# A change to a kernel

A Trainium2 kernel in Tile. Each change is traced through the code before it is run; then its result is given, and at the end why.

## The inputs

From the reference program:

~~~python
D_MODEL = 1024
BATCH = 1
SEQ = 512
DEPTH = 1
CTX_LEN = 256
GRID_W = 64
CHUNK = 64
EPS = 1e-6
GLA_HEADS = 4
GLA_DK = D_MODEL // 2
GLA_DV = D_MODEL
GLA_DK_HEAD = GLA_DK // GLA_HEADS
GLA_DV_HEAD = GLA_DV // GLA_HEADS
GLA_RANK = 16
GLA_TAU = 16.0
MLSTM_HEADS = 4
MLSTM_DK = D_MODEL // 2
MLSTM_DV = D_MODEL
MLSTM_DK_HEAD = MLSTM_DK // MLSTM_HEADS
MLSTM_DV_HEAD = MLSTM_DV // MLSTM_HEADS
MLSTM_CONV = 3
D_FF = -(-8 * D_MODEL // (3 * 256)) * 256
IN_SIZES = (GLA_DK, GLA_DK, GLA_DV, GLA_DV, 2 * GLA_RANK,
            MLSTM_DK, MLSTM_DK, MLSTM_DV, MLSTM_DV, 4 * MLSTM_HEADS,
            2 * D_MODEL)
N_IN = sum(IN_SIZES)
kernel_name = 'hybrid_gla_mlstm_prefix_dit_block'
_first_inputs = setup_inputs
_narrow_inputs = setup_inputs
~~~

The reference program's inputs, by name, type and shape:

~~~text
x: float32 [1, 512, 1024]
c: float32 [1, 1024]
ctx: float32 [1, 256, 1024]
c_ctx: float32 [1024]
w_ada: float32 [1, 1024, 6144]
b_ada: float32 [1, 6144]
norm1_g: float32 [1, 1024]
w_in: float32 [1, 1024, 8240]
gla_w_up: float32 [1, 2, 16, 512]
gla_b_dec: float32 [1, 2, 512]
gla_norm_g: float32 [1, 1024]
mlstm_conv_w: float32 [1, 3, 1024]
mlstm_conv_b: float32 [1, 1024]
mlstm_b_gate: float32 [1, 4, 4]
mlstm_norm_g: float32 [1, 1024]
w_br_gla: float32 [1, 1024, 1024]
w_br_mlstm: float32 [1, 1024, 1024]
w_out: float32 [1, 1024, 1024]
norm2_g: float32 [1, 1024]
w_ffn_in: float32 [1, 1024, 5632]
w_ffn_out: float32 [1, 2816, 1024]
final_g: float32 [1024]
~~~

## The kernel

This version passes the check below. Parts that the changes do not touch are left out, as marked.

~~~python
from contextlib import ExitStack
import numpy as np
import concourse.bass as bass
import concourse.tile as tile
from concourse import mybir
from concourse._compat import with_exitstack
F32 = mybir.dt.float32
F32R = mybir.dt.float32r
I32 = mybir.dt.int32
AF = mybir.ActivationFunctionType
ALU = mybir.AluOpType
PSUM = bass.MemoryType.PSUM
P = 128
D = 1024
SEQ = 512
CTX = 256
TOK = CTX + SEQ
NK = D // P
GRID_W = 64
ROWS = SEQ // GRID_W
CH = 128
NCH = TOK // CH
H = 4
DKH = 128
DVH = 256
TAU = 16.0
NFF = 22
EPS = 1e-6
BIG = 1e30
QSCALE = DKH ** -0.5
BLK = 1032
NRAW, NHI, NLO = 3, 4, 4
R_P3 = 0.6
W2A, W2B, M2 = 3, 2, (4, 1, 1, 0)
LOADS = """
    a10 a11 a30 c1 a12 c0 a13 a33 a32 a31 a20 w0 a21 a01 w1 x0 a22 x1 x2 a00 x3 a23 a02 a03
"""
WHOLE = "00 02 03 10 11 12 13 21 22 30 31 32"
ORDER = """
# ... lines 40 to 45 left out
TCARGS = dict(schedule_with_timeline_sim=True)
EW = NCH * (CH + 1)
V_BADA = 0
V_N1 = 48
V_N2 = 56
V_FIN = 64
V_GN = 72
V_MN = 80
V_CW = 88
V_CB = 112
V_BDEC = 120
V_BI = 128
V_BF = 129
NV = 130
@with_exitstack
def block_kernel(ctx: ExitStack, tc: tile.TileContext, a, out):
    nc = tc.nc
    vec, act, pool, pe, sync = nc.vector, nc.scalar, nc.gpsimd, nc.tensor, nc.sync
    cst = ctx.enter_context(tc.tile_pool(name="cst", bufs=1))
    wp = ctx.enter_context(tc.tile_pool(name="wp", bufs=1))
    bp = ctx.enter_context(tc.tile_pool(name="bp", bufs=1))
    sp = ctx.enter_context(tc.tile_pool(name="sp", bufs=1))
    pp = ctx.enter_context(tc.tile_pool(name="pp", bufs=1, space=PSUM))
    def blk(name, dt=F32):
        return bp.tile([P, BLK], dt, name=name, tag="blk", bufs=29)
    def mid(name):
        return bp.tile([P, EW], F32, name=name, tag="mid", bufs=8)
    def tmp(name, dt=F32):
        return bp.tile([P, 516], dt, name=name, tag="tmp", bufs=7)
    def psm(name):
        return pp.tile([P, 512], F32, name=name, tag="mm", bufs=4)
    def psx(name):
        return pp.tile([P, 512], F32, name=name, tag="mx", bufs=4)
    def small(name, n, bufs=2):
        return sp.tile([P, n], F32, name=name, tag=name, bufs=bufs)
    def vc(i, n=1):
        return vcol[:, i:i + n]
    def interleave(main, fill, rate=1.0):
        due, more = 0.0, True
        for _ in main:
            due += rate
            while more and due >= 1.0:
                due -= 1.0
                more = next(fill, StopIteration) is not StopIteration
        drain(fill)
    def chain(*gens):
        for g in gens:
            yield from g
    def drain(*gens):
        for g in gens:
            for _ in g:
                pass
    ones = cst.tile([P, P], F32, name="ones")
# ... lines 99 to 101 left out
    cc = cst.tile([P, NK, 2], F32, name="cc")
# ... lines 103 to 106 left out
    for n in LOADS.split():
# ... lines 108 to 112 left out
        elif n[0] == "w":
            raw = wp.tile([P, NK, P], F32, name="wraw", tag="wraw", bufs=NRAW)
# ... lines 115 to 121 left out
    vcol = cst.tile([P, NV], F32, name="vcol")
    act.dma_start(vcol, a["vec"])
    ident = cst.tile([P, P], F32, name="ident")
# ... lines 125 to 129 left out
    sel = cst.tile([P, 8], F32R, name="sel")
    def xk(k):
        return xb[k // 2][:, (k % 2) * 512:(k % 2) * 512 + 512]
    def ck(k):
        return cb[k // 4][:, (k % 4) * 256:(k % 4) * 256 + 256]
    silc = cst.tile([P, NK, 4], F32, name="silc")
# ... lines 136 to 138 left out
    epsc = cst.tile([P, 1], F32, name="epsc")
    vec.memset(epsc, EPS)
    halfd = cst.tile([P, P], F32, name="halfd")
    vec.memset(halfd, -0.5 / D)
    def rsqrt(v, n, nm):
        y = small("rs_y" + nm, n)
        t = small("rs_t" + nm, n)
        vec.tensor_scalar(y.bitcast(I32), v.bitcast(I32), 1, None, op0=ALU.logical_shift_right)
        vec.tensor_scalar(y.bitcast(I32), y.bitcast(I32), -1, 0x5F3759DF, op0=ALU.mult, op1=ALU.add)
        for _ in range(3):
            vec.tensor_tensor(t, y, y, op=ALU.mult)
            vec.scalar_tensor_tensor(t, t, -0.5, v, op0=ALU.mult, op1=ALU.mult)
            vec.scalar_tensor_tensor(y, t, 1.5, y, op0=ALU.add, op1=ALU.mult)
        return y
    def sumsq_step(acc, ap, k, eng=vec):
        sq = tmp("sq")[:, :ap.shape[1]] if k else acc
        act.activation(sq, ap, AF.Square)
        if k:
            eng.tensor_tensor(acc, acc, sq, op=ALU.add)
    def part_sum(*parts):
        ps = psx("st")[:, :parts[0].shape[1]]
        for i, t in enumerate(parts):
            pe.matmul(ps, lhsT=halfd, rhs=t, start=i == 0, stop=i == len(parts) - 1)
        return ps
    def inv_seed(y, ps):
        act.activation(y, ps, AF.Abs_reciprocal_sqrt, scale=-2.0, bias=epsc)
    def inv_newton(y, ps):
        t = tmp("rn")[:, :y.shape[1]]
        vec.scalar_tensor_tensor(t, ps, -0.5 * EPS, y, op0=ALU.add, op1=ALU.mult)
        vec.tensor_tensor(t, t, y, op=ALU.mult)
        vec.scalar_tensor_tensor(y, t, 1.5, y, op0=ALU.add, op1=ALU.mult)
    def inv_rms(ps):
        y = tmp("ry")[:, :ps.shape[1]]
        inv_seed(y, ps)
        inv_newton(y, ps)
        return y
    def split(hi, lo, src):
        act.copy(hi, src)
        vec.tensor_tensor(lo, src, hi.bitcast(F32), op=ALU.subtract)
    def wload(src, shape=(P, NK, P)):
        raw = wp.tile(list(shape), F32, name="wraw", tag="wraw", bufs=NRAW)
        sync.dma_start(raw[:, :src.shape[1]], src)
        return raw, src.shape[1]
    def wsplit(raw, n):
        hi = wp.tile(list(raw.shape), F32R, name="whi", tag="whi", bufs=NHI)
        lo = wp.tile(list(raw.shape), F32R, name="wlo", tag="wlo", bufs=NLO)
        split(hi[:, :n], lo[:, :n], raw[:, :n])
        return hi, lo
    def wtile(src, shape=(P, NK, P)):
        return wsplit(*wload(src, shape))
    def wtile_blk(src):
        def v3(name, dt):
            return blk(name, dt)[:, :1024].rearrange("p (k c) -> p k c", c=src.shape[2])
        raw = v3("wraw", F32)
        sync.dma_start(raw, src)
        hi, lo = v3("whb", F32R), v3("wlb", F32R)
        split(hi, lo, raw)
        return hi, lo
    def mm3(ps, wh, wl, xh, xl, first, last):
        pe.matmul(ps, lhsT=wh, rhs=xh, start=first, stop=False)
        pe.matmul(ps, lhsT=wh, rhs=xl, start=False, stop=False)
        pe.matmul(ps, lhsT=wl, rhs=xh, start=False, stop=last)
    s4 = cst.tile([P, NK, 2, 2], F32, name="s4")
    scr = cst.tile([P, NK, 4], F32R, name="scr")
# ... lines 203 to 208 left out
    def uh(k, s=slice(0, 512)):
        return ub[k][:, s]
    def ul(k, s=slice(0, 512)):
        return ub[k][:, slice(s.start + 512, s.stop + 512)]
    def uch(k, s=slice(0, 256)):
        o = (k % 2) * 512
        return ucb[k // 2][:, slice(o + s.start, o + s.stop)]
    def ucl(k, s=slice(0, 256)):
        o = (k % 2) * 512 + 256
        return ucb[k // 2][:, slice(o + s.start, o + s.stop)]
    ps_lr, ps_lrc = psm("ps_lr"), psm("ps_lrc")
    ps_k0, ps_k0c = psm("ps_k0"), psm("ps_k0c")
    lrg = [wp.tile([P, NK, P], F32R, name="whi", tag="whi", bufs=NHI),
           wp.tile([P, NK, P], F32R, name="wlo", tag="wlo", bufs=NLO)]
    gk0 = [wp.tile([P, NK, P], F32R, name="whi", tag="whi", bufs=NHI),
           wp.tile([P, NK, P], F32R, name="wlo", tag="wlo", bufs=NLO)]
    st_ = {}
    lats, ctxs = ([st[1] for st in map(str, ORDER.split()) if st[0] == c and st[1:].isdigit()] for c in "gh")
    def mod_args(op, k):
        if op[0] == "u":
            return uh(k), ul(k), xk(k), bcx, s4[:, k, 1, 0:1], s4[:, k, 0, 0:1]
        return uch(k), ucl(k), ck(k), bcc, s4[:, k, 1, 1:2], s4[:, k, 0, 1:2]
    def g0(ps1, ps2, n, h, l, k, f, e):
        mm3(ps1[:96, :n], lrg[0][:, k, :96], lrg[1][:, k, :96], h, l, f, e)
        mm3(ps2[:, :n], gk0[0][:, k, :], gk0[1][:, k, :], h, l, f, e)
    def step(name):
# ... lines 235 to 267 left out
        elif op == "H":
            g, c = divmod(i, 10)
            hi = [bp.tile([P, EW], F32R, name="ahi", tag="mid", bufs=8)[:, :512] for _ in range(2)]
# ... lines 271 to 273 left out
        elif op == "L":
# ... lines 275 to 277 left out
            lo = wp.tile([P, NK, P], F32R, name="alo", tag=tag, bufs=n).rearrange("p k c -> p (k c)")
# ... lines 279 to 302 left out
        elif op == "S":
            pt = st_.pop(f"T{i}")
            for q in range(2):
                vec.tensor_tensor(s4[:, 2 * i:2 * i + 2, q, :],
                                  pt[:, 4 * q:4 * q + 4].rearrange("p (k n) -> p k n", k=2),
                                  vc(V_BADA + 8 * q + 2 * i, 2).unsqueeze(2).to_broadcast([P, 2, 2]), op=ALU.add)
            vec.scalar_tensor_tensor(s4[:, 2 * i:2 * i + 2, 1, :], s4[:, 2 * i:2 * i + 2, 1, :], 1.0,
                                     vc(V_N1 + 2 * i, 2).unsqueeze(2).to_broadcast([P, 2, 2]),
                                     op0=ALU.add, op1=ALU.mult)
        elif op in ("ut", "ct"):
# ... lines 313 to 315 left out
        elif op in ("uh", "ch"):
            hi, lo, src, bc, scale, shift = mod_args(op, i)
            act.activation(hi, st_[f"{op[0]}t{i}"], AF.Identity, bias=shift)
        elif op in ("ul", "cl"):
            hi, lo, src, bc, scale, shift = mod_args(op, i)
# ... lines 321 to 333 left out
    rmask = cst.tile([P, EW], F32, name="rmask")
    sync.dma_start(rmask, a["rmask"])
    act.copy(sel, selw)
    def proj(w, ps, lat=True):
        for k in range(NK):
            if lat:
                mm3(ps, w[0][:, k, :], w[1][:, k, :], uh(k), ul(k), k == 0, k == NK - 1)
            else:
                mm3(ps[:, :256], w[0][:, k, :], w[1][:, k, :], uch(k), ucl(k), k == 0, k == NK - 1)
    def v_loads(wsrc, gq):
        return [wtile(wsrc[gq, i], (P, 2, 512)) for i in range(4)]
    def v_alloc(aug, nm):
        w_ = 257 if aug else 256
        vb = [blk(f"v{nm}{i}") for i in range(3)]
        return [vb[c // 2][:, (c % 2) * 2 * w_:(c % 2 + 1) * 2 * w_].rearrange("p (h d) -> p h d", d=w_)
                for c in range(NCH)]
# ... lines 350 to 395 left out
    e64 = cst.tile([P, 8, NCH], F32, name="e64")
    gl = cst.tile([P, 8, NCH], F32, name="gl")
    et, qd, kd = {}, {}, {}
    def gla_decay(h):
# ... lines 400 to 404 left out
        for dh in dhs:
            e = mid(f"E{dh}")
            ev = e.rearrange("p (c t) -> p c t", t=CH + 1)
            et[dh] = (e, ev)
            bcol = vc(V_BDEC + dh)
            for t, c0, c1 in tzv[dh]:
                n = (c1 - c0) * CH
# ... lines 412 to 471 left out
    def cbc(ap, n=NCH):
        return ap.unsqueeze(2).to_broadcast([ap.shape[0], n, CH])
    def row(dh):
        return (dh // 4) * 32 + dh
    CHAIN = ((0, 1, 2, 3, 4, 5), (1, 0, 5, 4, 3, 2))
    rrb = blk("rrb", F32R)
    gcol = cst.tile([P, NCH, 8], F32, name="gcol")
    wkc = cst.tile([P, NCH, 8], F32, name="wkc")
    emq = cst.tile([P, 4, 8], F32, name="emq")
    decb = cst.tile([P, 8, NCH], F32, name="decb")
    mcb = cst.tile([P, 8, NCH], F32, name="mcb")
    c6 = cst.tile([64, 6, NCH], F32, name="c6")
    def rev(ap):
        return ap[:, ::-1]
    def mlstm_rows():
        R = slice(0, 64)
# ... lines 488 to 526 left out
        vec.tensor_tensor(gla, gm, mc, op=ALU.max)
        vec.tensor_tensor(dec, mc, gla, op=ALU.subtract)
        vec.tensor_tensor(gv, gv, cbc(mc), op=ALU.max)
# ... lines 530 to 546 left out
        def rows8(pv, o):
            for d in range(2):
                yield pv[:, :, o + 36 * d:o + 36 * d + 4], slice(4 * d, 4 * d + 4)
# ... lines 550 to 573 left out
    def head_norm(ssq, op, nm):
        v = small("hv", 8)
        vec.tensor_scalar(v, ssq, 1.0 / DVH, EPS, op0=ALU.mult, op1=ALU.add)
        r = rsqrt(v, 8, "h")
        for i in range(8):
            o = op[i // 4][:, (i % 4) * DVH:(i % 4 + 1) * DVH]
            vec.tensor_scalar(o, o, r[:, i:i + 1], None, op0=ALU.mult)
    def gla_mix(h0, gv, go):
        hs_ = (h0, h0 + 1)
        am, T = {}, {}
        for h in hs_:
            a2 = blk(f"a2_{h}")
            for d in range(2):
# ... lines 587 to 593 left out
                s3 = s.rearrange("p (c t) -> p c t", t=CH)
                pool.affine_select(s3, s3, [[0, 4], [sgn, CH]], ALU.is_ge, 0.0, base=0, channel_multiplier=-sgn)
                vec.tensor_tensor(qd[dh], qd[dh], cbc(gl[:, dh, 1 + d:5 + d], 4), op=ALU.mult)
            am[h] = a2[:, 0:512]
# ... lines 598 to 627 left out
        for t in range(4):
# ... lines 629 to 636 left out
            for x in range(2):
                jk = tmp("jk")[:, :DVH]
                act.activation(jk, og[:, x * DVH:(x + 1) * DVH], AF.Square, accum_out=ssq[:, 2 * t + x:2 * t + x + 1])
            yield
        head_norm(ssq, go, "g")
        yield
    mq, mk = {}, {}
    def conv(pads, n, j, dst, scale):
        w = [vc(V_CW + i * 8 + j) for i in range(3)]
        t = tmp("cvt")[:, :n]
        vec.tensor_scalar(t, pads[:, 1:n + 1], w[1], vc(V_CB + j), op0=ALU.mult, op1=ALU.add)
        vec.scalar_tensor_tensor(t, pads[:, 0:n], w[0], t, op0=ALU.mult, op1=ALU.add)
        vec.scalar_tensor_tensor(t, pads[:, 2:n + 2], w[2], t, op0=ALU.mult, op1=ALU.add)
        act.activation(dst, t, AF.Sigmoid)
        vec.scalar_tensor_tensor(dst, t, scale, dst, op0=ALU.mult, op1=ALU.mult)
    def pad_copy(ps, n):
        pd = tmp("pd")
        vec.tensor_scalar(pd[:, 0:n + 2:n + 1], ps[:, 0:2], 0.0, 0.0, op0=ALU.min, op1=ALU.max)
        act.copy(pd[:, 1:n + 1], ps[:, :n])
        return pd
    def mlstm_qk(h):
        mk[h] = mid(f"mk{h}")[:, :TOK]
        w = wtile(a["wmqk"][4 + h])
        ps = psm("ps_mk")
        proj(w, ps)
        conv(pad_copy(ps, 512), 512, 4 + h, mk[h][:, CTX:TOK], QSCALE)
        yield
        ps = psm("ps_mkc")
        proj(w, ps, False)
        conv(pad_copy(ps, 256), 256, 4 + h, mk[h][:, 0:CTX], QSCALE)
        yield
        if h % 2 == 0:
            mq["b"] = blk(f"mq{h}")
        mq[h] = mq["b"][:, (h % 2) * 512:(h % 2) * 512 + 512]
        w = wtile(a["wmqk"][h])
        ps = psm("ps_mq")
        proj(w, ps)
        conv(pad_copy(ps, 512), 512, h, mq[h], 1.0)
        yield
    def mlstm_mix(h0, mv, mo):
        hs_ = (h0, h0 + 1)
        pm, qs = {}, {}
        for h in hs_:
            pss = psx("ps_S")
            for t in range(4):
                pe.matmul(pss[:, t * CH:(t + 1) * CH], lhsT=mk[h][:, CTX + t * CH:CTX + (t + 1) * CH],
                          rhs=mq[h][:, t * CH:(t + 1) * CH], start=True, stop=True)
            pmb = blk(f"pm{h}")
            qsb = blk(f"qs{h}")
            for d in range(2):
                dh = d * 4 + h
                one = sel[:, dh:dh + 1].to_broadcast([P, P])
                psd = psx("ps_D")
                pe.matmul(psd, lhsT=one, rhs=rrb[:, :SEQ], start=True, stop=True)
                pm[dh] = pmb[:, d * 512:(d + 1) * 512]
                qs[dh] = qsb[:, d * 512:(d + 1) * 512]
                for t in range(4):
                    s = slice(t * CH, (t + 1) * CH)
                    vec.tensor_scalar(pm[dh][:, s], psd[:, s], gcol[:, 2 + t, dh:dh + 1], 0.0, op0=ALU.add, op1=ALU.min)
                act.activation(pm[dh], pm[dh], AF.Exp)
                sgn = 1 if d == 0 else -1
                p3_ = pm[dh].rearrange("p (c t) -> p c t", t=CH)
                pool.affine_select(p3_, p3_, [[0, 4], [sgn, CH]], ALU.is_ge, 0.0, base=0, channel_multiplier=-sgn)
                for t in range(4):
                    s = slice(t * CH, (t + 1) * CH)
                    act.activation(qs[dh][:, s], psd[:, s], AF.Exp, bias=mcb[:, dh, 2 + t:3 + t])
                vec.tensor_tensor(pm[dh], pss, pm[dh], op=ALU.mult)
                vec.tensor_tensor(qs[dh], qs[dh], mq[h], op=ALU.mult)
                yield
        kw = {}
        def keys(cs, dirs):
            ps = psx("ps_mkT")
            for x in range(4):
                h, c = h0 + x // 2, cs[x % 2]
                pe.transpose(ps[:, x * P:(x + 1) * P], mk[h][:, c * CH:(c + 1) * CH], ident)
            for dd in dirs:
                t = tmp("kw")
                for x in range(2):
                    d = dd if dd is not None else x
                    dst = t[:, :512].rearrange("p (h c t) -> p h c t", h=2, t=P)[:, :, x]
                    src = ps.rearrange("p (h c t) -> p h c t", h=2, t=P)[:, :, x]
                    wk = wkc[:, cs[x], 4 * d + h0:4 * d + h0 + 2]
                    vec.tensor_tensor(dst, src, wk.unsqueeze(2).to_broadcast([P, 2, P]), op=ALU.mult)
                    for h in hs_:
                        o = (h - h0) * 256 + x * P
                        kw[(4 * d + h, cs[x])] = t[:, o:o + P]
        ssq = small("ssq", 8)
        prev, seen = {}, set()
        for i in range(5):
            if i == 0:
                keys((0, 1), (0, 1))
            elif i == 2:
                keys((2, 5), (None,))
            elif i == 3:
                keys((3, 4), (0, 1))
            cn = [mid(f"cn{h}_{i}") for h in hs_]
            for x in range(4):
                h, d = h0 + x // 2, x % 2
                dh, c = 4 * d + h, CHAIN[d][i]
                ps = psx("ps_mU")
                pe.matmul(ps[:, :257], lhsT=kw[(dh, c)], rhs=mv[c][:, h - h0, :], start=True, stop=True)
                cur = cn[x // 2][:, d * 257:d * 257 + 257]
                if i == 0:
                    act.copy(cur, ps[:, :257])
                else:
                    vec.scalar_tensor_tensor(cur, prev[dh], decb[:, dh, c:c + 1], ps[:, :257],
                                             op0=ALU.mult, op1=ALU.add)
                prev[dh] = cur
            yield
            if i == 0:
                continue
            for x in range(4):
                h, d = h0 + x // 2, x % 2
                dh, t = 4 * d + h, CHAIN[d][i + 1] - 2
                s = slice(t * CH, (t + 1) * CH)
                ps = psx("ps_h")
                pe.matmul(ps[:, :257], lhsT=pm[dh][:, s], rhs=mv[2 + t][:, h - h0, :], start=True, stop=False)
                pe.matmul(ps[:, :257], lhsT=qs[dh][:, s], rhs=prev[dh], start=False, stop=True)
                dn = small("dn", 2, 4)
                vec.scalar_tensor_tensor(dn[:, 0:1], ps[:, 256:257], -1.0, emq[:, t, dh:dh + 1],
                                         op0=ALU.mult, op1=ALU.max)
                vec.tensor_tensor(dn[:, 0:1], ps[:, 256:257], dn[:, 0:1], op=ALU.max)
                vec.reciprocal(dn[:, 1:2], dn[:, 0:1])
                o = (t % 2) * 512 + (h - h0) * DVH
                o = mo[t // 2][:, o:o + DVH]
                if (h, t) not in seen:
                    seen.add((h, t))
                    act.activation(o, ps[:, :DVH], AF.Copy, scale=dn[:, 1:2])
                else:
                    vec.scalar_tensor_tensor(o, ps[:, :DVH], dn[:, 1:2], o, op0=ALU.mult, op1=ALU.add)
                    jk = tmp("jk")[:, :DVH]
                    q_ = 2 * t + h - h0
                    act.activation(jk, o, AF.Square, accum_out=ssq[:, q_:q_ + 1])
            yield
        head_norm(ssq, mo, "m")
        yield
    def rowmaj(ap):
        return ap.rearrange("p (c r) -> p r c", r=ROWS)
    def r3(ap):
        return ap.rearrange("p (r c) -> p r c", c=GRID_W)
    def gate(wsrc, func, dst, perm):
        w = wtile(wsrc)
        ps = psm("ps_g")
        proj(w, ps)
        if perm:
            act.activation(r3(dst), rowmaj(ps), func)
        else:
            act.activation(dst, ps, func)
    def halves(n, nm):
        bl_ = [blk(f"{nm}{i}") for i in range((n + 1) // 2)]
        return [bl_[i // 2][:, (i % 2) * 512:(i % 2) * 512 + 512] for i in range(n)]
    def to_feat(o_pairs, gate_, v0, nm):
        ys = []
        drain(feat_gen(o_pairs, gate_, v0, nm, ys))
        return ys
    def feat_gen(o_pairs, gate_, v0, nm, ys):
        for j in range(8):
            ps = psx("ps_t" + nm)
            for t in range(4):
                o = (t % 2) * 512 + (j % 4) * P
                pe.transpose(ps[:, t * P:(t + 1) * P], o_pairs[j // 4][t // 2][:, o:o + P], ident)
            y = tmp("yf")[:, :512]
            vec.scalar_tensor_tensor(y, ps, vc(v0 + j), gate_[j], op0=ALU.mult, op1=ALU.mult)
            yb_ = blk(f"y{nm}{j}", F32R)
            split(yb_[:, 0:512], yb_[:, 512:1024], y)
            ys.append((yb_[:, 0:512], yb_[:, 512:1024]))
            yield
    ws = v_loads(a["wgv"], 0)
    gv = v_alloc(False, "g0")
    interleave(chain(gla_decay(0), gate_rows(), gla_decay(1)),
               v_proj(ws, gv, False, lambda: gq.update({0: wtile_blk(a["wgq"][0])})))
    drain(gla_qk(0), gla_qk(1))
    go = [[blk(f"go{p_}{i}") for i in range(2)] for p_ in range(1)]
    interleave(gla_mix(0, gv, go[0]), chain(gla_decay(2), gla_qk(2), gla_decay(3), gla_qk(3)))
    ws = v_loads(a["wgv"], 1)
    gv = v_alloc(False, "g1")
    go.append([])
    vp, rows, mix = v_proj(ws, gv, False), mlstm_rows(), gla_mix(2, gv, go[1])
    for _ in range(NCH - 1):
        next(vp)
        next(rows, None)
    for _ in range(2):
        next(mix)
    drain(vp, rows)
    ucm = []
    for k in range(NK):
        t = blk(f"ucm{k}", F32R)
        for i, cp in enumerate((act.copy if k % 3 else vec.tensor_copy, vec.tensor_copy)):
            s = slice(512 * i, 512 * i + 512)
            cp(t[:, s].rearrange("p (c r) -> p c r", r=ROWS),
               ub[k][:, s].bitcast(F32).rearrange("p (r c) -> p c r", c=GRID_W))
        ucm.append(t)
    ub[:] = ucm
    go[1] += [blk(f"go1{i}") for i in range(2)]
    interleave(mix, chain(mlstm_qk(0), mlstm_qk(1)))
    ws = v_loads(a["wmv"], 0)
    mv = v_alloc(True, "m0")
    drain(v_proj(ws, mv, True))
    mo = [[blk(f"mo0{i}") for i in range(2)]]
    interleave(mlstm_mix(0, mv, mo[0]), chain(mlstm_qk(2), mlstm_qk(3)))
    ws = v_loads(a["wmv"], 1)
    mv = v_alloc(True, "m1")
    drain(v_proj(ws, mv, True))
    mo.append([blk(f"mo1{i}") for i in range(2)])
    p3 = halves(8, "p3_")
    def p3_gen():
        for j in range(8):
            gate(a["wp3"][j], AF.Silu, p3[j], True)
            yield
    interleave(mlstm_mix(2, mv, mo[1]), p3_gen(), R_P3)
    yg = to_feat(go, p3, V_GN, "g")
    crow = blk("crow")[:, :D]
    sync.dma_start(crow, a["crow"].partition_broadcast(P))
    act.activation(crow, crow, AF.Silu)
    ada = cst.tile([P, 32], F32, name="ada")
    def ada_rows():
        for j in range(32):
            wr = blk("wr")[:, :D]
            sync.dma_start(wr, a["wada_b"][:, j, :])
            pool.tensor_tensor(wr, wr, crow, op=ALU.mult)
            act.activation(wr, wr, AF.Identity, accum_out=ada[:, j:j + 1])
            yield
    def mm_tile(w, ps, ys, s=slice(0, 512)):
        for k in range(NK):
            mm3(ps, w[0][:, k, :], w[1][:, k, :], ys[k][0][:, s], ys[k][1][:, s], k == 0, k == NK - 1)
    ya = halves(8, "ya_")
    def branch_a():
        for j in range(8):
            gate(a["wp10"][j], AF.Sigmoid, ya[j], True)
            w = wtile(a["wbg"][j])
            ps = psm("ps_br")
            mm_tile(w, ps, yg)
            vec.tensor_tensor(ya[j], ps, ya[j], op=ALU.mult)
            yield
    def prod(ps, w, x, first):
        if len(x) == 2:
            x = [[z[:, k * 256:k * 256 + 256] for z in x] for k in range(4)]
        for k in range(4):
            c = slice(k * P, k * P + P)
            for i, (y, z) in enumerate(((0, 0), (0, 1), (1, 0))):
                pe.matmul(ps[:, :256], lhsT=w[y][:, c], rhs=x[k][z], start=first and k + i == 0,
                          stop=k == 3 and i == 2, skip_group_check=not first)
    def flat(t):
        return t.rearrange("p k c -> p (k c)")
    class Pair:
        def __init__(self, src, j):
            self.j = j
            self.raw = [flat(wload(src[2 * j + i])[0]) for i in range(2)]
            self.b11, self.b21 = self.raw[0][:, :512], self.raw[0][:, 512:]
            self.b12, self.b22 = self.raw[1][:, :512], self.raw[1][:, 512:]
            self.g = {}
        def sums(self):
            self.t21, self.t34 = blk("t21")[:, :1024], blk("t34")[:, :1024]
            self.t2, self.t1 = self.t21[:, :512], self.t21[:, 512:]
            self.t3, self.t4 = self.t34[:, :512], self.t34[:, 512:]
        def t(self, n):
            o, p_, q_ = {1: (self.t1, self.b11, self.b12), 2: (self.t2, self.t1, self.b22),
                         3: (self.t3, self.b12, self.b22), 4: (self.t4, self.t2, self.b21)}[n]
            vec.tensor_tensor(o, p_, q_, op=ALU.add)
        def hi(self, n, early=False):
            if n == 4:
                g4 = blk("g4", F32R)
                h, l, src = (g4[:, :512],), (g4[:, 512:1024],), (self.b22,)
            elif early:
                src = {1: lambda: (self.b11, self.b21), 2: lambda: (self.t2, self.t1)}[n]()
                h, l = ([bp.tile([P, EW], F32R, name=f"e{n}", tag="mid", bufs=8)[:, :512] for _ in range(2)]
                        for _ in range(2))
            else:
                src = ({1: lambda: self.raw[0], 2: lambda: self.t21, 3: lambda: self.t34}[n](),)
                h = (flat(wp.tile([P, NK, P], F32R, name=f"g{n}h", tag="whi", bufs=NHI)),)
                l = (flat(wp.tile([P, NK, P], F32R, name=f"g{n}l", tag="wlo", bufs=NLO)),)
            self.g[n] = (h, l, src)
            for x, y in zip(h, src):
                act.copy(x, y)
        def lo(self, n):
            for h, l, src in zip(*self.g[n]):
                vec.tensor_tensor(l, src, h.bitcast(F32), op=ALU.subtract)
        def half(self, n, i=0):
            if len(self.g[n][0]) > 1 or n == 4:
                return self.g[n][0][i], self.g[n][1][i]
            return self.g[n][0][0][:, 512 * i:512 * i + 512], self.g[n][1][0][:, 512 * i:512 * i + 512]
    MAN = {mybir.EngineType.PE, mybir.EngineType.DVE, mybir.EngineType.Activation}
    A, B = slice(0, 256), slice(256, 512)
    gs = {}
    su = {}
    def s_gen():
        def part(k, s):
            return ub[k][:, :1024].bitcast(F32).rearrange("p (h t) -> p h t", h=2)[:, :, s]
        units = []
        for i in range(8):
            t = bp.tile([P, EW], F32R, name="su", tag="mid", bufs=8)
            units += [t[:, 256 * n:256 * n + 256] for n in range(3)]
        f, f3 = blk("sf")[:, :1024], blk("sf3")[:, :1024]
        gs[3] = f3
        def diff(o, x, y):
            d = tmp("sd")[:, :512].rearrange("p (h t) -> p h t", h=2)
            vec.tensor_tensor(d, x, y, op=ALU.subtract)
            vec.tensor_tensor(o, d[:, 0], d[:, 1], op=ALU.add)
        def halve(n):
            su[n] = [(units.pop(0), units.pop(0)) for _ in range(4)]
            for k in range(4):
                act.copy(su[n][k][0], f[:, 256 * k:256 * k + 256])
                vec.tensor_tensor(su[n][k][1], f[:, 256 * k:256 * k + 256], su[n][k][0].bitcast(F32), op=ALU.subtract)
        for k in range(4):
            diff(f[:, 256 * k:256 * k + 256], part(k, B), part(k + 4, B))
            yield
        halve(1)
        yield
        for k in range(4):
            diff(f3[:, 256 * k:256 * k + 256], part(k, A), part(k, B))
            yield
        for n, o, op in ((2, 0, ALU.subtract), (5, 4, ALU.add)):
            for k in range(4):
                for h in range(2):
                    c = f[:, 256 * k:256 * k + 256]
                    vec.tensor_tensor(c, c, part(k + o, A)[:, h], op=op)
                yield
            halve(n)
            yield
    def s3_split():
        su[3] = [(ub[k][:, 256:512], ub[k][:, 768:1024]) for k in range(4)]
        for k in range(4):
            c = gs[3][:, 256 * k:256 * k + 256]
            act.copy(su[3][k][0], c)
            vec.tensor_tensor(su[3][k][1], c, su[3][k][0].bitcast(F32), op=ALU.subtract)
    def gate_slot(w, nx, late, o0, o1):
        U11, U12, U22 = ([(ub[k][:, s], ub[k][:, slice(s.start + 512, s.stop + 512)]) for k in range(k0, k0 + 4)]
                         for k0, s in ((0, A), (4, A), (4, B)))
        X, Y, Z = psm("ps_X"), psm("ps_Y"), psx("ps_Z")
        e1, e2, cc = tmp("e1"), tmp("e2"), tmp("cc")
        p1, u2, q5, u3 = e1[:, :256], e1[:, 256:512], e2[:, :256], e2[:, 256:512]
        prod(X, w.half(1), U11, True)
        late()
        act.copy(p1, X[:, :256])
        if nx:
            nx.sums()
            nx.t(1)
            nx.t(3)
            nx.t(2)
            nx.hi(1)
            nx.t(4)
        prod(Y, w.half(1, 1), U12, True)
        vec.tensor_tensor(p1, Y[:, :256], p1, op=ALU.add)
        if nx:
            nx.lo(1)
            nx.hi(2)
        prod(X, w.half(2), su[2], False)
        act.copy(u2, X[:, :256])
        act.activation(o0[:, A], p1, AF.Sigmoid)
        if nx:
            nx.hi(4)
            nx.lo(2)
        prod(Z, w.half(2, 1), su[1], True)
        act.copy(q5, Z[:, :256])
        if nx:
            nx.hi(3)
            nx.lo(4)
        prod(X, w.half(3), su[3], False)
        act.copy(u3, X[:, :256])
        if nx:
            nx.lo(3)
        vec.tensor_tensor(cc[:, B], q5, u3, op=ALU.subtract)
        prod(Z, w.half(4), su[5], False)
        vec.tensor_tensor(cc[:, A], Z[:, :256], u2, op=ALU.subtract)
        prod(X, w.half(3, 1), U22, False)
        def end():
            act.activation(o0[:, B], X[:, :256], AF.Sigmoid)
            act.activation(o1, cc[:, :512], AF.Sigmoid)
        return end
    interleave(branch_a(), chain(ada_rows(), s_gen()), 6.5)
    vec.tensor_tensor(ada, ada, vc(V_BADA + 16, 32), op=ALU.add)
    g1c, sh2c, sc2c, g2c = (ada[:, 8 * i:8 * i + 8] for i in range(4))
    a2c = cst.tile([P, 8], F32, name="a2c")
    vec.scalar_tensor_tensor(a2c, sc2c, 1.0, vc(V_N2, 8), op0=ALU.add, op1=ALU.mult)
    p8, pbs, ym = [], [], []
    feat = feat_gen(mo, p8, V_MN, "m", ym)
    s3_split()
    w = Pair(a["wp8"], 0)
    w.sums()
    for n in (1, 3, 2, 4):
        w.t(n)
    for n in (1, 2, 3, 4):
        w.hi(n)
        w.lo(n)
    with tc.manual_schedule(engines=MAN):
        late = lambda: None
        for j in range(8):
            t = blk(f"gt{j}")
            o = [t[:, 0:512], t[:, 512:1024]]
            (p8 if j < 4 else pbs).extend(o)
            nx = None
            if j < 7:
                nx = Pair(a["wp8"], j + 1) if j < 3 else Pair(a["wp10"], j + 1)
            late = gate_slot(w, nx, late, *o)
            if 4 < j < 7:
                next(feat)
                next(feat)
            w = nx
        late()
    drain(feat)
    yb = []
    for j in range(8):
        pb = pbs[j]
        w = wtile(a["wbm"][j])
        ps = psm("ps_br")
        mm_tile(w, ps, ym)
        vec.tensor_tensor(pb, ps, pb, op=ALU.mult)
        y = tmp("yf")[:, :512]
        vec.tensor_tensor(r3(y), rowmaj(pb), r3(ya[j]), op=ALU.add)
        t = blk(f"yb{j}", F32R)
        split(t[:, 0:512], t[:, 512:1024], y)
        yb.append((t[:, 0:512], t[:, 512:1024]))
    x1, x1t = [], []
    for i in range(4):
        t = blk(f"x1_{i}")
        x1t.append(t)
        sync.dma_start(t[:, :1024], a["x"][:, 2 * i:2 * i + 2, :])
        x1 += [t[:, 0:512], t[:, 512:1024]]
    def resid(ps, j, s, gcol_):
        vec.scalar_tensor_tensor(x1[j][:, s], ps, gcol_[:, j:j + 1], x1[j][:, s], op0=ALU.mult, op1=ALU.add)
    ww = [wtile_blk(a["wo"][j]) for j in range(4, 8)]
    for j in range(4):
        w = wtile(a["wo"][j])
        ps = psm("ps_wo")
        mm_tile(w, ps, yb)
        resid(ps, j, slice(0, 512), g1c)
    wff = [wtile(a["wfi"][i]) for i in range(4)]
    hf = []
    def h_alloc(j):
        if j < 14:
            if j % 2 == 0:
                st_["hb"] = blk(f"hf{j}")
            hf.append(st_["hb"][:, (j % 2) * 512:(j % 2) * 512 + 512])
        else:
            hf.append(mid(f"hf{j}")[:, :512])
    def wo_half(j, s, acc, k0=0, k1=NK, ps=None):
        ps = ps if ps is not None else psm("ps_wo")
        for k in range(k0, k1):
            mm3(ps[:, :256], ww[j - 4][0][:, k, :], ww[j - 4][1][:, k, :], yb[k][0][:, s], yb[k][1][:, s],
                k == 0, k == NK - 1)
        if k1 == NK:
            resid(ps[:, :256], j, s, g1c)
            sq = tmp("sq")[:, :256]
            act.activation(sq, x1[j][:, s], AF.Square)
            if j < 7:
                vec.tensor_tensor(acc, acc, sq, op=ALU.add)
            return sq
        return ps
    uf, a_hi, a_lo = [], [], []
    def mod2(h, bc):
        s = (A, B)[h]
        due = []
        def lo():
            i_, c_ = due.pop(0)
            vec.tensor_tensor(a_lo[i_][:, c_], uf[i_][:, c_], a_hi[i_][:, c_].bitcast(F32), op=ALU.subtract)
        for k in range(NK):
            i, c = 2 * h + k // 4, slice((k % 4) * 256, (k % 4) * 256 + 256)
            if k % 4 == 0:
                uf.append(blk(f"uf{i}"))
                a_hi.append(blk(f"ah{i}", F32R))
                a_lo.append(blk(f"al{i}", F32R))
            vec.scalar_tensor_tensor(uf[i][:, c], x1[k][:, s], a2c[:, k:k + 1], bc, op0=ALU.mult, op1=ALU.mult)
            act.activation(uf[i][:, c], uf[i][:, c], AF.Identity, bias=sh2c[:, k:k + 1])
            if k in (4, 6):
                lo()
            if k % 2:
                c = slice((k % 4 - 1) * 256, (k % 4 + 1) * 256)
                act.copy(a_hi[i][:, c], uf[i][:, c])
                due.append((i, c))
            yield
        lo()
        lo()
        yield
    def steps(g, n):
        for _ in range(n):
            next(g, None)
    def ff_k(pss, ts, k, h):
        i, c = 2 * h + k // 4, slice((k % 4) * 256, (k % 4) * 256 + 256)
        for ps, w in zip(pss, ts):
            mm3(ps[:, :256], w[0][:, k, :], w[1][:, k, :], a_hi[i][:, c], a_lo[i][:, c], k == 0, k == NK - 1)
    def swiglu_half(pa, pb, j, s):
        sl = tmp("sl")[:, s]
        act.activation(sl, pa, AF.Silu)
        vec.tensor_tensor(hf[j][:, s], sl, pb, op=ALU.mult)
    sb = {}
    def s_sum(n):
        a11, a12, a21, a22 = (u[:, :1024] for u in uf)
        o, p_, q_, op = {1: (a22, a21, a22, ALU.subtract), 3: (a21, a11, a21, ALU.subtract),
                         2: (a11, a22, a11, ALU.subtract), 5: (a12, a12, a11, ALU.add)}[n]
        vec.tensor_tensor(o, p_, q_, op=op)
        sb[n] = (o, blk(f"s{n}h", F32R)[:, :1024], blk(f"s{n}l", F32R)[:, :1024])
    def s_hi(n):
        act.copy(sb[n][1], sb[n][0])
    def s_lo(n):
        vec.tensor_tensor(sb[n][2], sb[n][0], sb[n][1].bitcast(F32), op=ALU.subtract)
    def pair_slot(w, nx, late, first=False):
        j = w.j
        h_alloc(j)
        X, Y, Z = psm("ps_X"), psm("ps_Y"), psx("ps_Z")
        e1, e2, sl, cc = tmp("e1"), tmp("e2"), tmp("sl"), tmp("cc")
        p1, u2, q5, u3 = e1[:, :256], e1[:, 256:512], e2[:, :256], e2[:, 256:512]
        prod(X, w.half(1), A11, True)
        if not first:
            late()
        act.copy(p1, X[:, :256])
        if nx:
            nx.sums()
            nx.t(1)
            nx.t(3)
            nx.t(2)
            if not first:
                nx.hi(1)
            nx.t(4)
        prod(Y, w.half(1, 1), A12, True)
        vec.tensor_tensor(p1, Y[:, :256], p1, op=ALU.add)
        if nx and not first:
            nx.lo(1)
            nx.hi(2)
        prod(X, w.half(2), sb[2][1:], False)
        act.copy(u2, X[:, :256])
        if not first:
            act.activation(sl[:, A], p1, AF.Silu)
        if nx and not first:
            nx.hi(4)
            nx.lo(2)
        prod(Z, w.half(2, 1), sb[1][1:], True)
        act.copy(q5, Z[:, :256])
        if nx and not first:
            nx.hi(3)
            nx.lo(4)
        prod(X, w.half(3), sb[3][1:], False)
        act.copy(u3, X[:, :256])
        if first:
            nx.hi(1)
            act.activation(sl[:, A], p1, AF.Silu)
            late()
            nx.hi(2)
            nx.lo(1)
            nx.hi(4)
            nx.hi(3)
            nx.lo(2)
            nx.lo(4)
        if nx:
            nx.lo(3)
        vec.tensor_tensor(cc[:, B], q5, u3, op=ALU.subtract)
        prod(Z, w.half(4), sb[5][1:], False)
        vec.tensor_tensor(cc[:, A], Z[:, :256], u2, op=ALU.subtract)
        prod(X, w.half(3, 1), A22, False)
        def end():
            act.activation(sl[:, B], X[:, :256], AF.Silu)
            vec.tensor_tensor(hf[j], sl[:, :512], cc[:, :512], op=ALU.mult)
        return end
    accs = [tmp(f"acc2{i}")[:, :256] for i in range(2)]
    for i, s in enumerate((A, B)):
        for j in range(4):
            sumsq_step(accs[i], x1[j][:, s], j)
    with tc.manual_schedule(engines=MAN):
        act.activation(junk, ones[:, 0:1], AF.Abs_reciprocal_sqrt)
        for j in range(4, 8):
            last = wo_half(j, A, accs[0])
        ps = wo_half(4, B, accs[1], 0, W2A)
        m = mod2(0, inv_rms(part_sum(accs[0], last)))
        steps(m, M2[0])
        wo_half(4, B, accs[1], W2A, NK, ps)
        steps(m, M2[1])
        wo_half(5, B, accs[1])
        steps(m, M2[2])
        wo_half(6, B, accs[1])
        steps(m, M2[3])
        w2 = Pair(a["wfi"], 2)
        w2.sums()
        w2.t(1)
        w2.hi(1, True)
        w2.t(2)
        last = wo_half(7, B, accs[1])
        drain(m)
        w2.hi(2, True)
        w2.t(3)
        w2.t(4)
        pss = [pf("ps_f") for pf in (psm, psm, psx, psx)]
        for k in range(W2B):
            ff_k(pss, wff, k, 0)
        m = mod2(1, inv_rms(part_sum(accs[1], last)))
        act.activation(junk, ones[:, 0:1], AF.Silu)
        for k in range(W2B, NK):
            ff_k(pss, wff, k, 0)
        drain(m)
        A11, A12, A22 = ((a_hi[i], a_lo[i]) for i in (0, 1, 3))
        h_alloc(0)
        h_alloc(1)
        s_sum(1)
        s_sum(3)
        for j in range(2):
            swiglu_half(pss[2 * j][:, :256], pss[2 * j + 1][:, :256], j, A)
        pss = [psx("ps_f") for _ in range(2)]
        for k in range(NK):
            ff_k(pss, wff[:2], k, 1)
        s_hi(1)
        s_sum(2)
        s_hi(2)
        s_hi(3)
        w2.lo(1)
        w2.lo(2)
        s_lo(1)
        w2.hi(4)
        w2.hi(3)
        s_sum(5)
        s_lo(2)
        s_hi(5)
        s_lo(3)
        swiglu_half(pss[0][:, :256], pss[1][:, :256], 0, B)
        pss = [psm("ps_f") for _ in range(2)]
        for k in range(NK):
# ... lines 1250 to 1253 left out
        def late():
            swiglu_half(pss[0][:, :256], pss[1][:, :256], 1, B)
        w = w2
        for j in range(2, NFF):
            nx = Pair(a["wfi"], j + 1) if j + 1 < NFF else None
            late = pair_slot(w, nx, late, j == 2)
            w = nx
        late()
    hs = []
    for j in range(NFF):
        t = blk(f"h{j}", F32R)
        act.copy(t[:, :512], hf[j])
        (pool if j % 4 == 3 else vec).tensor_tensor(t[:, 512:1024], hf[j], t[:, :512].bitcast(F32), op=ALU.subtract)
        hs.append((t[:, :512], t[:, 512:1024]))
    def ffn_out(ps, ws, s):
        for k in range(NFF):
            w = ws[k // 8]
            mm3(ps, w[0][:, k % 8, :], w[1][:, k % 8, :], hs[k][0][:, s], hs[k][1][:, s], k == 0, k == NFF - 1)
    acc3 = blk("acc3")[:, :512]
    for j in range(8):
        ws = [wtile(a["wfo"][j, :, k0:k0 + n, :]) for k0, n in ((0, 8), (8, 8), (16, 6))]
        if j < 7:
            ps = psm("ps_fo")
            ffn_out(ps, ws, slice(0, 512))
            resid(ps, j, slice(0, 512), g2c)
            sq = blk("sq3")[:, :512] if j else acc3
            act.activation(sq, x1[j], AF.Square)
            if j:
                vec.tensor_tensor(acc3, acc3, sq, op=ALU.add)
            vec.tensor_scalar(x1[j], x1[j], vc(V_FIN + j), None, op0=ALU.mult)
    def fo7(ps, s, k0, k1):
        for k in range(k0, k1):
            w = ws[k // 8]
            mm3(ps[:, :256], w[0][:, k % 8, :], w[1][:, k % 8, :], hs[k][0][:, s], hs[k][1][:, s], k == 0, k == NFF - 1)
        if k1 == NFF:
            resid(ps[:, :256], 7, s, g2c)
            last = blk("sq3")[:, :256]
            act.activation(last, x1[7][:, s], AF.Square)
            return last
    def fin(s, bc):
        for n, (k0, k1) in enumerate(((0, 2), (2, 4), (4, 6), (6, 8))):
            o = x1t[k0 // 2][:, :1024].rearrange("p (k t) -> p k t", k=2)[:, k0 % 2:(k1 - 1) % 2 + 1, s]
            if k1 < 8:
                vec.tensor_tensor(o, o, bc.unsqueeze(1).to_broadcast([P, k1 - k0, 256]), op=ALU.mult)
            else:
                vec.tensor_tensor(o[:, 0], o[:, 0], bc, op=ALU.mult)
                vec.scalar_tensor_tensor(o[:, 1], o[:, 1], vc(V_FIN + 7), bc, op0=ALU.mult, op1=ALU.mult)
            (sync if n % 2 else act).dma_start(out[:, k0:k1, s], o)
    with tc.manual_schedule(engines=MAN):
# ... lines 1303 to 1312 left out
def _layout(x, c, ctx, c_ctx, w_ada, b_ada, norm1_g, w_in, gla_w_up, gla_b_dec, gla_norm_g,
# ... lines 1314 to 1316 left out
    def feat(v):
        return np.asarray(v).reshape(-1, P).T
    def tiles(w):
        k, n = w.shape
        return np.ascontiguousarray(w.reshape(k // P, P, n // P, P).transpose(2, 1, 0, 3))
    def vpieces(w):
        return np.ascontiguousarray(w.reshape(4, 2, P, 2, 512).transpose(3, 0, 2, 1, 4))
# ... lines 1324 to 1328 left out
    r["cc"] = np.ascontiguousarray(np.stack([feat(np.asarray(c)[0]), feat(c_ctx)], axis=-1))
    r["crow"] = np.ascontiguousarray(np.asarray(c)[0])
    wa = w_ada[:, :2048].reshape(NK, P, 2, 4, 256)
    r["wada_a"] = np.ascontiguousarray(wa.transpose(3, 1, 0, 2, 4)).reshape(4, P, NK, 512)
# ... lines 1333 to 1344 left out
    r["wmv"] = vpieces(w_in[:, 4128:5152])
    r["wp8"] = tiles(w_in[:, 5152:6176])
    r["wp10"] = tiles(w_in[:, 6192:8240])
    wup = np.zeros((3, 2, 16, 2, 4, P), f)
# ... lines 1349 to 1357 left out
    v = np.zeros((P, NV), f)
    v[:, V_BADA:V_BADA + 48] = feat(np.asarray(b_ada)[0])
    v[:, V_N1:V_N1 + 8] = feat(np.asarray(norm1_g)[0])
    v[:, V_N2:V_N2 + 8] = feat(np.asarray(norm2_g)[0])
    v[:, V_FIN:V_FIN + 8] = feat(final_g)
    v[:, V_GN:V_GN + 8] = feat(np.asarray(gla_norm_g)[0])
# ... lines 1364 to 1388 left out
def kernel(**inputs):
# ... lines 1390 to 1394 left out
    for name, v in lay.items():
        arrays[f"in_{name}"] = v
        aps[name] = nc.dram_tensor(f"in_{name}", v.shape, mybir.dt.from_np(v.dtype), kind="ExternalInput").ap()
    out = nc.dram_tensor("out_0", (P, NK, SEQ), F32, kind="ExternalOutput").ap()
# ... lines 1399 to 1404 left out
~~~

## The check

Each version is built for the chip and then run in the instruction-level simulator with its race detector on. The run must end, and the outputs must be finite and agree with the reference within bounds. A version can fail by a data race, a semaphore race, a deadlock, NaN or inf, wrong values, a read of memory that it has not written, or a refusal by the build. The simulator fills memory that was never written with NaN and refuses most reads of bytes that still belong to an earlier tile. Tile gives a tile its slot at its first write; tiles of one tag take their slots in the order in which the code first writes them, while other ready work may be reordered; a deadlock over slots is found when the kernel is built. The race detector takes semaphore waits and drains, with what follows from them, as order. Queue order serves between TensorE's matmuls and transposes, except in the row-tile case below; on another engine it does not order a compute instruction's write after an earlier compute instruction's read, whatever the distance. It also counts as data races, when nothing orders them, two engines on one PSUM bank and 32-partition quadrant, reads included; two matmuls from different row tiles of one tiling mode into one bank and quadrant; and two Pool instructions in which different Q7 cores both read or both write the same 16 partitions, the cores being counted from each operand's start partition. A wait on an engine's compute instruction covers its earlier compute instructions. Most reads of SBUF or PSUM bytes last written under another tensor's name are refused, padding included.

## Change 1, to the kernel above

~~~diff
--- before.py
+++ after.py
@@ -853,8 +853,7 @@
         for j in range(32):
             wr = blk("wr")[:, :D]
             sync.dma_start(wr, a["wada_b"][:, j, :])
-            pool.tensor_tensor(wr, wr, crow, op=ALU.mult)
-            act.activation(wr, wr, AF.Identity, accum_out=ada[:, j:j + 1])
+            vec.scalar_tensor_tensor(wr, wr, 1.0, crow, op0=ALU.mult, op1=ALU.mult, accum_out=ada[:, j:j + 1])
             yield
     def mm_tile(w, ps, ys, s=slice(0, 512)):
         for k in range(NK):
@@ -1003,7 +1002,22 @@
             act.activation(o0[:, B], X[:, :256], AF.Sigmoid)
             act.activation(o1, cc[:, :512], AF.Sigmoid)
         return end
-    interleave(branch_a(), chain(ada_rows(), s_gen()), 6.5)
+    rows = ada_rows()
+    first = Pair(a["wp8"], 0)
+    def first_prep():
+        first.sums()
+        for n in (1, 3, 2, 4):
+            first.t(n)
+            yield
+        for n in (1, 2, 4):
+            first.hi(n)
+            first.lo(n)
+            yield
+    def some(g, n):
+        for _ in range(n):
+            next(g)
+            yield
+    interleave(branch_a(), chain(s_gen(), some(rows, 16), first_prep()), 5.5)
     vec.tensor_tensor(ada, ada, vc(V_BADA + 16, 32), op=ALU.add)
     g1c, sh2c, sc2c, g2c = (ada[:, 8 * i:8 * i + 8] for i in range(4))
     a2c = cst.tile([P, 8], F32, name="a2c")
@@ -1011,11 +1025,8 @@
     p8, pbs, ym = [], [], []
     feat = feat_gen(mo, p8, V_MN, "m", ym)
     s3_split()
-    w = Pair(a["wp8"], 0)
-    w.sums()
-    for n in (1, 3, 2, 4):
-        w.t(n)
-    for n in (1, 2, 3, 4):
+    w = first
+    for n in (3,):
         w.hi(n)
         w.lo(n)
     with tc.manual_schedule(engines=MAN):
@@ -1038,6 +1049,7 @@
     for j in range(8):
         pb = pbs[j]
         w = wtile(a["wbm"][j])
+        drain(some(rows, 2))
         ps = psm("ps_br")
         mm_tile(w, ps, ym)
         vec.tensor_tensor(pb, ps, pb, op=ALU.mult)
~~~

### Trace

1. The diff, hunk by hunk.
 - `ada_rows`: a GpSimd multiply plus a ScalarE accumulate become one VectorE `scalar_tensor_tensor` into `wr` (tag "blk") with `accum_out=ada[:, j:j + 1]`.
 - Before `interleave`: `rows` and `first = Pair(a["wp8"], 0)` (two "wraw" tiles) are created, along with generators `first_prep` (tags "blk", "whi", "wlo") and `some`.
 - `interleave`: the fill becomes `chain(s_gen(), some(rows, 16), first_prep())`, rate 5.5.
 - After `s3_split()`: only `hi(3)`, `lo(3)` remain there.
 - Loop over `a["wbm"]`: each trip adds `drain(some(rows, 2))`.

2. The new VectorE instruction. `wr` and `crow` are SBUF tiles [P, 1024] F32. The immediate is 1.0, the output is in place over `wr`, and the accumulator output is one column of `ada`. Operation: (wr * 1.0) * crow, summed along the row, as the old pair did. Each `wr` is written by `sync.dma_start(wr, ...)`, and `crow` by its DMA and a Silu, all ahead of it under the same names. VectorE reaches SBUF; partitions all start at 0. The removed GpSimd multiply and ScalarE pass took only their own waits with them; Tile derives the new DMA-to-VectorE ones from the operands. This is legal.

3. Fill length. `s_gen` yields 4 + 1 + 4 + 2 × (4 + 1) = 19 times. `some(rows, 16)` yields 16. `first_prep` yields 4 + 3 = 7. The total is 42. `branch_a` yields 8 times, giving floor(8 × 5.5) = 44 turns. After trip j=0, 5 steps have run; after j=3, 22 (so three rows); after j=6, 38 (all 16 rows, and t(1), t(3), t(2)); after j=7 everything. `drain(fill)` would take any remainder. So after `interleave` exactly rows j = 0..15 have been issued.

4. Does `first` starve "wraw"? It holds 2 of NRAW = 3 slots from its DMAs until `t(...)` and `hi(4)` have read them. `branch_a` calls `wtile` twice per trip, each needing one raw tile that is released after its `split`. Slots come from a free pool, so the third slot serves in turn. `hi(1)` and `hi(2)` take "whi"/"wlo" slots only after trip j=7 has been issued, and `hi(3)` takes a third of 4. No cycle is seen.

5. "blk" slots, 29. `crow` now lives past the manual section, one more than before. At j=6 in that section, around `nx.hi(4)`: `ub` 8, `mo` 4, `ya` 4 (eight halves), `crow` 1, `gt1`..`gt6` 6 (gt0 was last read by the first two `feat` steps at j=5), `ym` 2, g4 of the current pair 1, and `t21`, `t34`, g4 of the next pair 3. That is 29, an exact fit. At the end of the slot, `t21`, `t34` and the old g4 are dead before two more `ym` blocks arrive. During the interleave, after `s_gen`: `ub` 8, `mo` 4, `yg` 8, `ya` 4, `crow` 1, `sf3` 1 = 26, leaving three for `wr`, or for `t21`, `t34` and g4. Tight, yet it fits.

6. Later rows in the `wbm` loop: 8 trips × 2 = rows 16..31, two per trip: j=0 gives 16 and 17, j=4 gives 24 and 25, j=7 gives 30 and 31. So all 32 columns of `ada` are written eventually. When is `ada` first read?

7. The line right after the interleave is unchanged: `vec.tensor_tensor(ada, ada, vc(V_BADA + 16, 32), op=ALU.add)`. It reads all 32 columns [P, 32]. From step 3, columns 0..15 have a writer by then; columns 16..31 do not, their writers coming after the manual section. Could the scheduler pull those writers ahead? Tile tracks dependencies in the order traced: the add's write of columns 16..31 precedes the later `accum_out` writes, which must follow it. So the add meets columns 16..31 unwritten on every schedule.

8. What do those bytes hold? `ada = cst.tile([P, 32], F32, name="ada")` has its own tag in pool `cst`, bufs=1, and no printed line gives those columns another writer. No earlier tile shares that slot, so the refusal for an earlier tile's bytes does not apply on the printed lines. Memory never written is NaN, so the add puts NaN + b_ada = NaN into columns 16..31.

9. Does the NaN travel? `sc2c` is `ada[:, 16:24]`. The next use is `vec.scalar_tensor_tensor(a2c, sc2c, 1.0, vc(V_N2, 8), op0=ALU.add, op1=ALU.mult)`, before any of rows 16..31. So all eight columns of `a2c` are NaN, and nothing rewrites `a2c`. In `mod2`, `uf[i][:, c]` is x1 × `a2c[:, k:k + 1]` × bc, which is NaN everywhere; it feeds `a_hi`, `a_lo`, the feed-forward products, `hf`, and then `resid` into `x1` and `out`.

10. Second effect of the same move: rows 16..31 later overwrite `ada` after the bias add, so `g2c` (columns 24..31) would be finite but without b_ada. That would be a wrong value on its own, masked by the NaN in `a2c`. `g1c` and `sh2c` (columns 0..15) are complete and biased.

11. Remaining place: `s3_split()` reads `gs[3]`, set in `s_gen`, and writes `ub[k]` bytes in `A`'s neighbour ranges whose readers in `s_gen` are already traced; its placement is unchanged. `w = first` reads t34 written by t(3) and t(4). Both close. The omitted parts of `gla_mix`, `step` and the others do not touch these lines.

12. Ranking. Certain on every schedule is the read of `ada[:, 16:32]` ahead of its writers. It is at root a read of unwritten memory, but the fresh slot delivers NaN rather than a refusal, and that NaN reaches `a2c` and the output. The missing bias on `g2c` comes later. The build should go through, with "blk" exactly full. The forecast is a failure by NaN, with the unwritten-read class the nearest alternative.

Verdict before the run: it produces NaN or inf (chance of passing: 2 in 100).

### Result

The version read memory that it had not written, or went out of bounds.

~~~text
RuntimeError: Attempt to read data for sbuf tensor ada_3776 (id: 486) accessed memory that's partially uninitialized
~~~

## Trying a fix

Steps 7 and 8 found it: ada_3776 in the message is the tile `ada`, partially uninitialized because columns 16..31 have no writer when the 32-column bias add reads them. The simulator refused that read itself. The repair must place the second half's add, and `a2c`, after row 31.

~~~diff
--- before.py
+++ after.py
@@ -1019,8 +1019,7 @@
             yield
     interleave(branch_a(), chain(s_gen(), some(rows, 16), first_prep()), 5.5)
-    vec.tensor_tensor(ada, ada, vc(V_BADA + 16, 32), op=ALU.add)
+    vec.tensor_tensor(ada[:, 0:16], ada[:, 0:16], vc(V_BADA + 16, 16), op=ALU.add)
     g1c, sh2c, sc2c, g2c = (ada[:, 8 * i:8 * i + 8] for i in range(4))
     a2c = cst.tile([P, 8], F32, name="a2c")
-    vec.scalar_tensor_tensor(a2c, sc2c, 1.0, vc(V_N2, 8), op0=ALU.add, op1=ALU.mult)
     p8, pbs, ym = [], [], []
     feat = feat_gen(mo, p8, V_MN, "m", ym)
@@ -1059,4 +1058,6 @@
         split(t[:, 0:512], t[:, 512:1024], y)
         yb.append((t[:, 0:512], t[:, 512:1024]))
+    vec.tensor_tensor(ada[:, 16:32], ada[:, 16:32], vc(V_BADA + 32, 16), op=ALU.add)
+    vec.scalar_tensor_tensor(a2c, sc2c, 1.0, vc(V_N2, 8), op0=ALU.add, op1=ALU.mult)
     x1, x1t = [], []
     for i in range(4):
~~~

Rows 0..15 precede the first add and rows 16..31 the second, each with its own bias columns. `a2c` is first read in `mod2` and `g2c` after the feed-forward part, both later than the second add; `g1c` and `sh2c` lie in the first half. No tile is added, and the build already accepted the full "blk" tag of 29. What remains is a value or race fault later in the run that the refusal hid, which seems unlikely. Chance of passing: 91 in 100.

The patched version passed the check.

The run confirms that splitting the bias add and moving `a2c` removes the refused read; the patched version was not run on a chip. This cures the fault, and with it the overwritten bias of `g2c`. It gives up no part of the change: rows 16..31 stay in the `wbm` loop. "Steps 7 and 8 found it" is half true: they found the unwritten columns, but step 8 expected the add to run and give NaN, where the read was refused.

## Why change 1 failed

The deciding rule is the check's: a VectorE add's read of memory not written is refused, and a later write of the same tile does not help, since it must follow the add that reads and writes those columns. Before the change, `chain(ada_rows(), s_gen())` was drained by `interleave`, so all 32 columns had writers before the add.

A chip would be harmed too, though not run: by the code, `a2c` would be built from leftover bytes, and `g2c` would lose its bias.

The trace in hindsight. The forecast outcome, NaN, was wrong: the run stopped at the read itself. Steps 3, 6 and 7 decided it: 16 rows before the add, 16 after; recounted, these hold (19 + 16 + 7 = 42 yields, 44 turns).

One clause of step 8 is false: "so the add puts NaN + b_ada = NaN". The read was refused, so the add produced nothing. Steps 9 and 12, and step 10's "masked by the NaN in `a2c`", build on it; "delivers NaN rather than a refusal" is false. Step 4's "until `t(...)` and `hi(4)` have read them" is false: `hi(1)` and `lo(1)` read `raw[0]`, and `lo(4)` reads `raw[1]`.

The slot doubts of steps 4 and 5 were settled by change 1 itself: a deadlock over slots is found when the kernel is built, and that version reached the simulator.

To carry over. When a change defers part of a generator that fills a tile column by column, compare the columns written so far with the slice that the first reader takes, and either narrow the reader to the columns written by then or move it behind the last writer of its slice. A read-and-write such as a bias add must also follow the writes of the columns that it updates, or they undo it. Under this check, an unwritten column is refused at a VectorE read such as this add's, before NaN can spread.
